# A change to a kernel

A Trainium2 kernel in Tile. Each change is traced through the code before it is run; then its result is given, and at the end why.

## The inputs

From the reference program:

~~~python
D_MODEL = 1024
BATCH = 1
SEQ = 1024
DEPTH = 2
DEC_BATCH = 8
DEC_SEQ = 1
PAST_LEN = 4096
PAGE_SIZE = 128
N_META = 16
N_A_LAYERS = DEPTH // 2
N_B_LAYERS = DEPTH - N_A_LAYERS
NORM_EPS = 1e-6
GDN_HEADS = 8
GDN_DK = 128
GDN_DV = 128
GDN_CONV = 4
GDN_CHUNK = 64
GDN_KEY = GDN_HEADS * GDN_DK
GDN_VAL = GDN_HEADS * GDN_DV
GDN_QKV = 2 * GDN_KEY + GDN_VAL
GDN_IN = GDN_QKV + GDN_VAL + 2 * GDN_HEADS
MLA_HEADS = 8
MLA_Q_LORA = 384
MLA_KV_LORA = 256
MLA_NOPE = 128
MLA_ROPE = 64
MLA_V = 128
MLA_SCALE = 1.0 / math.sqrt(MLA_NOPE + MLA_ROPE)
ROPE_THETA = 10000.0
Q_BLOCK = 128
D_FF = 2816
FFN_CONV = 3
kernel_name = 'yoco_gdn_mla_convffn_step'
~~~

The reference program's inputs, by name, type and shape:

~~~text
x_prompt: float32 [1, 1024, 1024]
x_sample: float32 [8, 1, 1024]
state_delta_S: float32 [1, 8, 8, 128, 128]
state_delta_conv: float32 [1, 8, 3, 3072]
state_ffn_conv: float32 [2, 8, 2, 5632]
cache_kv_latent: float32 [320, 128, 256]
cache_k_rope: float32 [320, 128, 64]
page_table: int32 [8, 32]
meta_tokens: float32 [16, 1024]
a_norm_pre: float32 [1, 1024]
a_norm_post: float32 [1, 1024]
a_w_in: float32 [1, 1024, 4112]
a_conv_w: float32 [1, 4, 3072]
a_log: float32 [1, 8]
a_dt_bias: float32 [1, 8]
a_out_norm: float32 [1, 128]
a_w_out: float32 [1, 1024, 1024]
kv_norm: float32 [1024]
kv_w_a: float32 [1024, 320]
kv_a_norm: float32 [256]
kv_w_uk: float32 [256, 8, 128]
kv_w_uv: float32 [256, 8, 128]
b_norm_pre: float32 [1, 1024]
b_norm_post: float32 [1, 1024]
b_w_q_a: float32 [1, 1024, 384]
b_q_a_norm: float32 [1, 384]
b_w_q_b: float32 [1, 384, 1536]
b_w_out: float32 [1, 1024, 1024]
f_norm_pre: float32 [2, 1024]
f_norm_post: float32 [2, 1024]
f_w_up: float32 [2, 1024, 5632]
f_conv_w: float32 [2, 3, 5632]
f_conv_b: float32 [2, 5632]
f_w_down: float32 [2, 2816, 1024]
~~~

## The kernel

This version passes the check below. Parts that the changes do not touch are left out, as marked.

~~~python
import heapq
import math
from contextlib import ExitStack
import numpy as np
import concourse.bass as bass
import concourse.tile as tile
from concourse import mybir
from concourse._compat import with_exitstack
F32 = mybir.dt.float32
F32R = mybir.dt.float32r
I32 = mybir.dt.int32
AF = mybir.ActivationFunctionType
# ... lines 13 to 16 left out
P = 128
D = 1024
KT = D // P
NS = 8
NM = 16
SEQ = 1024
NP = NM + SEQ
# ... lines 24 to 38 left out
PAST = 4096
PAGE = 128
CA = 0.4
CA0 = 0.65
CL = 1.25
# ... lines 44 to 55 left out
def tile_step(ctx: ExitStack, tc: tile.TileContext, I, O, stop=None):
# ... lines 57 to 81 left out
    mg = ctx.enter_context(tc.tile_pool(name="mm", bufs=2, space=PSUM))
# ... lines 83 to 85 left out
        return mg.tile([P, 512], F32, tag="mm", name=nm)
# ... lines 87 to 137 left out
    tiles.append((H - 1, 3))
# ... lines 139 to 145 left out
    with tc.tile_pool(name="init", bufs=2, reuse_waits="tile") as ip, \
            tc.tile_pool(name="initps", bufs=2, space=PSUM, reuse_waits="tile") as ipp:
# ... lines 148 to 194 left out
        PE.matmul(ps, wh, ah, start=start, stop=False)
        PE.matmul(ps, wh, al, start=False, stop=False)
# ... lines 197 to 200 left out
    def stat(pp, aps, n, dst, dim):
        sm = utile("st_sum")
        for k, a in enumerate(aps):
            sq = utile("st_sq") if k else sm
            A.activation(sq[:, :n], a, AF.Square)
            if k:
                V.tensor_tensor(sm[:, :n], sm[:, :n], sq[:, :n], op=ALU.add)
# ... lines 208 to 210 left out
    def boundary(pp, wide, c, wname, split=True, halves=False, store=False):
# ... lines 212 to 215 left out
        def add_sq(sm, k):
            sq = wide("sq") if k else sm
            A.activation(pair(sq), a_[:, k:k + 2, :], AF.Square)
            if k:
                V.tensor_tensor(sm[:, :2 * n], sm[:, :2 * n], sq[:, :2 * n], op=ALU.add)
# ... lines 221 to 256 left out
    def outp(w, src_d, groups, pool, p0, p1, first=False, skip=0, ob=4):
# ... lines 258 to 265 left out
        for gi, g in enumerate(groups):
            ws = nxt or prep(g)
            dq = (p1 - p0) * len(g) / tot
            for ci, c in enumerate(ORD):
# ... lines 270 to 272 left out
                for h, _ in g:
                    t = utile("of")
# ... lines 275 to 278 left out
                    hl.append((oh, ol))
# ... lines 280 to 292 left out
    def dump(nm):
        with tc.tile_pool(name="dump", bufs=1) as pool:
# ... lines 295 to 317 left out
    SP.dma_start(triu, I["c_triu"])
    stT = gp.tile([P, 24, 24], F32, name="stT")
    bt = gp.tile([C, NCK, H], F32, name="bt")
    nbt = gp.tile([C, NCK, H], F32, name="nbt")
    gc = gp.tile([C, NCK, H], F32, name="gc")
    egc = gp.tile([C, NCK, H], F32, name="egc")
    etl = gp.tile([C, NCK, H], F32, name="etl")
    eg8 = gp.tile([NS, H], F32, name="eg8")
    neg8 = gp.tile([NS, H], F32, name="neg8")
    be8 = gp.tile([NS, H], F32, name="be8")
    egB = gp.tile([P, NS, H], F32, name="egB")
    X = gp.tile([C, NCK, C], F32, name="X")
    Tt = gp.tile([P, NCK, 64], F32, name="Tt")
    kqz = gp.tile([P, NS * 64], F32, name="kqz")
    G.memset(X, 0.0)
    G.memset(Tt, 0.0)
    G.memset(kqz, 0.0)
    zp = es.enter_context(tc.tile_pool(name="gz", bufs=1, reuse_waits="tile"))
    hp = es.enter_context(tc.tile_pool(name="ghead", bufs=1, reuse_waits="tile"))
    rp = es.enter_context(tc.tile_pool(name="ggrp", bufs=2, reuse_waits="tile"))
    for g in range(6):
        srow = hp.tile([24, 512], F32, tag="Kh", name="srow", bufs=2)
        SP.dma_start(srow, I["state_delta_conv"][0, :, :, 512 * g:512 * g + 512].rearrange("s r c -> (s r) c"))
        ps = psA.tile([P, 512], F32, tag="g", name="psst")
        for j in range(4):
            PE.transpose(ps[:, 24 * j:24 * j + 24], srow[:, P * j:P * j + P], ident[:24, :24])
        V.tensor_copy(stT[:, 4 * g:4 * g + 4, :], ps[:, :96].rearrange("p (a b) -> p a b", b=24))
    SP.dma_start(O["s_delta_conv"][0, :, 0:2, :], I["state_delta_conv"][0, :, 1:3, :])
    def gates():
        yield 0.05
        for i in range(2):
            SP.dma_start(ud[i].rearrange("a b c -> a (b c)"), X[:NI].rearrange("p a b -> p (a b)")[:, 0:1024])
        scr = hp.tile([P, NCK * C], F32, tag="U", name="gscr", bufs=2)
        def part(o, n, w):
            return scr[:n, o:o + w]
        def gtile(o):
            return part(72 * o, C, 72).rearrange("p (a b) -> p a b", b=H)
        gmask = gtile(0)
        SP.dma_start(gmask, I["c_gmask"])
        dtb = part(288, P, H)
        SP.dma_start(dtb, I["a_dt_bias"][0].partition_broadcast(P))
        nea = part(296, P, H)
        SP.dma_start(nea, I["a_log"][0].partition_broadcast(P))
        A.activation(nea, nea, AF.Exp)
        V.tensor_scalar(nea, nea, -1.0, None, op0=ALU.mult)
        abT = hp.tile([2 * H, NS + PADT], F32, tag="KL", name="abT")
        G.memset(abT[:, T:], 0.0)
        wh, wl = wprep(wg, I["a_w_in"][0, :, 4096:4112].rearrange("(k p) m -> p k m", p=P), KT, 16, fold="a_pre",
                       out=lambda: hp.tile([P, KT * 16], F32R, tag="E", name="wab", bufs=2))
        for c, (t0, n) in enumerate(CH):
            yield 0.25 + 0.15 * c
            ps = psA.tile([P, 512], F32, tag="g", name="psab")
            proj(ps[:16, :n], wh, wl, c)
            A.copy(abT[:, t0:t0 + n], ps[:16, :n])
        def softplus_g(g, x, tmp):
            V.tensor_scalar(tmp, x, -1.0, None, op0=ALU.mult)
            V.tensor_tensor(tmp, tmp, x, op=ALU.min)
            A.activation(tmp, tmp, AF.Exp)
            V.tensor_scalar(tmp, tmp, 1.0, None, op0=ALU.add)
            A.activation(tmp, tmp, AF.Ln)
            V.scalar_tensor_tensor(g, x, 0.0, tmp, op0=ALU.max, op1=ALU.add)
        yield 0.6
        gt = gtile(1)
        ps = psA.tile([P, NCK, 16], F32, tag="g", name="psabt")
        for k in range(NCK):
            PE.transpose(ps[:C, k, :], abT[:, NS + C * k:NS + C * k + C], ident[:16, :16])
        ps8 = psA.tile([P, 16], F32, tag="g", name="psab8")
        PE.transpose(ps8[:NS, :], abT[:, 0:NS], ident[:16, :16])
        xa = gtile(2)
        tmp = gtile(3)
        V.tensor_tensor(xa, ps[:C, :, 0:8], dtb[:C].unsqueeze(1).to_broadcast([C, NCK, H]), op=ALU.add)
        softplus_g(gt, xa, tmp)
        V.tensor_tensor(gt, gt, nea[:C].unsqueeze(1).to_broadcast([C, NCK, H]), op=ALU.mult)
        V.tensor_tensor(gt, gt, gmask, op=ALU.mult)
        x8 = part(304, NS, H)
        t8 = part(312, NS, H)
        V.tensor_tensor(x8, ps8[:NS, 0:8], dtb[:NS], op=ALU.add)
        softplus_g(eg8, x8, t8)
        V.tensor_tensor(eg8, eg8, nea[:NS], op=ALU.mult)
        A.activation(eg8, eg8, AF.Exp)
# ... lines 398 to 404 stand in the diff
        ps1 = psA.tile([P, NCK, H], F32, tag="g", name="psgl")
        PE.matmul(ps1[:C], ones[:C, :C], gt, start=True, stop=True)
        V.tensor_tensor(etl, ps1[:C], gc, op=ALU.subtract)
        A.activation(etl, etl, AF.Exp)
        A.activation(egc, gc, AF.Exp)
        for t, x in ((bt, ps[:C, :, 8:16]), (be8, ps8[:NS, 8:16])):
            A.activation(t, x, AF.Exp, scale=-1.0)
# ... lines 412 to 418 stand in the diff
        V.tensor_copy(gcT, ps[:NCK * H, :])
        SP.dma_start(gcd, gcT)
# ... lines 421 to 430 stand in the diff
    live = {}
    def inproj(n0, n1, p0, p1):
        units = [(n, c) for n in range(n0, n1) for c in range(3)]
        if n0 == 0:
            units = [(n, c) for c in range(3) for n in range(2)] + units[6:]
        for i, (n, c) in enumerate(units):
            h, ti = tiles[n]
            hd = heads[h]
            tl = 8 * ti + h
            t0, m = CH[c]
            yield p0 + (p1 - p0) * i / len(units)
            if c == 0:
                prep(n)
                if ti == 3:
                    if h < H - 1:
                        y = zp.tile([P, T], F32, tag="z", name="z")
                    else:
                        y = hp.tile([P, T], F32, tag="Kh", name="z", bufs=2)
                    hd["z"] = y
                else:
                    if ti == 1:
                        hd["cs"] = rp.tile([P, 3, 11], F32, tag="cs", name="cs")
                    y = hd["qkv"[ti]] = hp.tile([P, 32 + PADT], F32, tag="qkv", name="qkv"[ti], bufs=6)
                live[n] = prepped.pop(n) + (y, None)
            wh, wl, y, last = live[n]
            ps = mtile("psu")
            proj(ps[:, :m], wh, wl, c)
            if c == 0:
                prep(n + 1)
            if ti == 3:
                A.copy(y[:, t0:t0 + m], ps[:, :m])
                if c == 2:
                    silu(y)
                continue
            cs = hd["cs"]
            u = utile("u")
            if c == 0:
                us = u[:, 0:32].rearrange("p (s r) -> p s r", r=4)
                G.tensor_copy(us[:, :, 0:3], stT[:, tl, :].rearrange("p (s r) -> p s r", r=3))
                G.memset(u[:, 32:35], 0.0)
                V.tensor_copy(us[:, :, 3], ps[:, 0:NS])
                A.copy(u[:, 35:35 + m - NS], ps[:, NS:m])
                G.tensor_copy(cs[:, ti, 0:8], us[:, :, 3])
                L, o = 32 + m - NS, 0
            else:
                G.tensor_copy(u[:, 0:3], last)
                A.copy(u[:, 3:3 + m], ps[:, :m])
                L, o = m, 24 + t0
            last = u[:, L:L + 3]
            live[n] = wh, wl, y, last
            if c == 2:
                G.tensor_copy(cs[:, ti, 8:11], last)
            A.activation(y[:, o:o + L], u[:, 0:L], AF.Copy, scale=acv[:, tl:tl + 1])
            for j in range(1, 4):
                V.scalar_tensor_tensor(y[:, o:o + L], u[:, j:j + L], acv[:, 24 * j + tl:24 * j + tl + 1], y[:, o:o + L],
                                       op0=ALU.mult, op1=ALU.add)
            if c == 2:
                silu(y[:, :LC])
                G.memset(y[:, LC:], 0.0)
    def ck(t, k):
        return t[:, 32 + C * k:32 + C * k + C]
    def sum_sq(dst, ps, g):
        sq = rp.tile([C, P], F32, tag="sq", name="sq")
        for i in range(3):
            A.activation(sq, ps[:C, i, :], AF.Square, accum_out=dst[:, 3 * g + i:3 * g + i + 1])
    def chunks(h, p0, p1):
        pos = lambda f: p0 + (p1 - p0) * f
        yield pos(0.0)
        hd = heads[h]
        kt = hd["k"]
        E = hd["E"] = hp.tile([C, NCK, C], F32, tag="E", name="E", bufs=2)
        Kh = hp.tile([C, NCK, P], F32, tag="Kh", name="Kh", bufs=2)
        U = hp.tile([C, NCK, C], F32, tag="U", name="U", bufs=2)
        ssk = rp.tile([C, NCK], F32, tag="ssk", name="ssk")
        ssq = rp.tile([C, NCK], F32, tag="ssq", name="ssq")
        egl = hd["egl"] = rp.tile([P, NCK], F32, tag="egl", name="egl")
        GCs = []
        for g in range(3):
            gs = slice(3 * g, 3 * g + 3)
            yield pos(0.02 + 0.10 * g)
            GC = rp.tile([P, 3, C], F32, tag="GC", name="GC", bufs=3)
            GCs.append(GC)
# ... lines 513 to 524 left out
            rk = rp.tile([C, 3], F32, tag="rk", name="rk")
            rsqrt(rk, ssk[:, gs], 1.0, C)
            V.tensor_tensor(Kh[:, gs, :], ps[:C], bc(rk, [C, 3, P]), op=ALU.mult)
            yield pos(0.07 + 0.10 * g)
# ... lines 529 to 532 left out
            yield pos(0.10 + 0.10 * g)
# ... lines 534 to 539 left out
        yield pos(0.32)
# ... lines 541 to 547 left out
        xs = rp.tile([3 * NI, 11, 32], F32, tag="xs", name="xs", bufs=1)
        SP.dma_start(xs, I["c_eye3"])
        yield pos(0.325)
        qt, vt = hd["q"], hd["v"]
        for g in range(3):
            gs = slice(3 * g, 3 * g + 3)
            yield pos(0.33 + 0.04 * g)
# ... lines 555 to 564 left out
        frq = hd["frq"] = rp.tile([C, NCK], F32, tag="frq", name="frq")
        frq2 = hd["frq2"] = rp.tile([C, NCK], F32, tag="frq2", name="frq2")
# ... lines 567 to 569 left out
        yield pos(0.45)
# ... lines 571 to 573 left out
        csT = rp.tile([11, 3, P], F32, tag="qkv8", name="csT")
# ... lines 575 to 580 left out
        qkv8 = hd["qkv8"] = rp.tile([NS, 3, P], F32, tag="qkv8", name="qkv8")
        A.copy(qkv8, ps[:NS])
        for j in range(31):
            yield pos(0.46 + 0.14 * j / 31)
            m, nr = 31 - j, j // 3 + 1
            tm = rp.tile([3 * NI, 176], F32, tag="tm", name="tm")
# ... lines 587 to 596 left out
        yield pos(0.72)
# ... lines 598 to 602 left out
        for g in range(3):
            yield pos(0.795 + 0.012 * g)
            psr[g] = psA.tile([P, 3, 64], F32, tag="g", name="psr")
            R[g] = rp.tile([P, 3, 64], F32, tag="R", name="R", bufs=3)
# ... lines 607 to 612 left out
        for g in range(3):
            gs = slice(3 * g, 3 * g + 3)
            yield pos(0.84 + 0.012 * g)
# ... lines 616 to 630 left out
        for g in range(3):
            yield pos(0.885 + 0.012 * g)
# ... lines 633 to 637 left out
        for g in range(3):
            gs = slice(3 * g, 3 * g + 3)
            yield pos(0.925 + 0.012 * g)
# ... lines 641 to 646 left out
        for g in range(3):
            gs = slice(3 * g, 3 * g + 3)
            yield pos(0.965 + 0.012 * g)
            KG = rp.tile([C, 3, P], F32, tag="KG", name="KG")
# ... lines 651 to 660 left out
    def recur(h, p0, p1):
        pos = lambda f: p0 + (p1 - p0) * f
        yield pos(0.0)
        hd = heads[h]
        qt, E, uB, KL, wT = hd["q"], hd["E"], hd["Vt"], hd["KL"], hd["wT"]
        frq, frq2, egl, qkv8 = hd["frq"], hd["frq2"], hd["egl"], hd["qkv8"]
        S = None
        done = []
        def turn():
            g, on = done.pop()
            ps = psA.tile([P, 3 * C], F32, tag="g", name="psot")
            for i in range(3):
                PE.transpose(ps[:, C * i:C * i + C], on[:, i, :], ident[:C, :C])
            n = 3 * C if g < 2 else NP - 6 * C
            o0 = NS + 3 * C * g
            og = rp.tile([P, 3 * P], F32, tag="on", name="og", bufs=1)
            V.scalar_tensor_tensor(og[:, :n], ps[:, :n], vc("a_out"), hd["z"][:, o0:o0 + n], op0=ALU.mult, op1=ALU.mult)
            SP.dma_start(og_d[h][:, o0:o0 + n], og[:, :n])
        Ss = hp.tile([P, NS, P], F32, tag="Ss", name="Ss")
        SP.dma_start(Ss, I["state_delta_S"][0, :, h].rearrange("s k v -> k s v"))
        for g in range(3):
            gs = slice(3 * g, 3 * g + 3)
            pso = psB.tile([P, 3, P], F32, tag="o", name="pso")
            for i in range(3):
                yield pos(0.7 * (3 * g + i) / 9)
                k = 3 * g + i
                if i == 2 and done:
                    turn()
                if S is None:
                    vn = uB[:, k, :]
                else:
                    p1_ = square()
                    PE.matmul(p1_[:C, :], wT[:, k, :], S, start=True, stop=True)
                    PE.matmul(pso[:C, i, :], ck(qt, k), S, start=True, stop=False)
                    vn = rp.tile([C, P], F32, tag="vn", name="vn")
                    V.scalar_tensor_tensor(vn, p1_[:C, :], nbt[:, k, h:h + 1], uB[:, k, :], op0=ALU.mult, op1=ALU.add)
                yield pos(0.7 * (3 * g + i + 0.5) / 9)
                p2 = square()
                PE.matmul(p2, KL[:, k, :], vn, start=True, stop=True)
                PE.matmul(pso[:C, i, :], E[:, k, :], vn, start=(S is None), stop=True)
                Sn = rp.tile([P, P], F32, tag="S", name="S")
                if S is None:
                    A.copy(Sn, p2)
                else:
                    V.scalar_tensor_tensor(Sn, S, egl[:, k:k + 1], p2, op0=ALU.mult, op1=ALU.add)
                S = Sn
            f = rp.tile([C, 3], F32, tag="f", name="f")
            sq = rp.tile([C, P], F32, tag="sq", name="sqo")
            for i in range(3):
                A.activation(sq, pso[:C, i, :], AF.Square, accum_out=f[:, i:i + 1])
            V.tensor_tensor(f, f, frq2[:, gs], op=ALU.mult)
            rsqrt(f, f, 1.0 / P, C)
            V.tensor_tensor(f, f, frq[:, gs], op=ALU.mult)
            on = rp.tile([C, 3, P], F32, tag="on", name="on", bufs=1)
            V.tensor_tensor(on, pso[:C], bc(f, [C, 3, P]), op=ALU.mult)
            done.append((g, on))
        SP.dma_start(O["p_delta_S"][0, 0, h], S)
        yield pos(0.72)
        sq = rp.tile([NS, 2, P], F32, tag="sq8", name="sq8", bufs=1)
        s2 = rp.tile([NS, 2], F32, tag="s28", name="s28")
        for i in range(2):
            A.activation(sq[:, i, :], qkv8[:, i, :], AF.Square, accum_out=s2[:, i:i + 1])
        rsqrt(s2, s2, 1.0, NS)
        V.tensor_scalar(s2[:, 0:1], s2[:, 0:1], DKS, None, op0=ALU.mult)
        V.tensor_tensor(qkv8[:, 0:2, :], qkv8[:, 0:2, :], bc(s2, [NS, 2, P]), op=ALU.mult)
        yield pos(0.75)
        ps = psA.tile([P, 2, NS], F32, tag="g", name="ps8t")
        for i in range(2):
            PE.transpose(ps[:, i, :], qkv8[:, i, :], ident[:NS, :NS])
        V.tensor_copy(kqz[:, 0:65 * 7 + 1:65], ps[:, 1, :])
        V.tensor_copy(kqz[:, 32:32 + 65 * 7 + 1:65], ps[:, 0, :])
        yield pos(0.82)
        turn()
        p8 = square()
        for s in range(NS):
            PE.matmul(p8[:64, :], kqz[:, 64 * s:64 * s + 64], Ss[:, s, :], start=(s == 0), stop=(s == NS - 1))
        vn = rp.tile([NS, P], F32, tag="vn", name="vn8")
        V.scalar_tensor_tensor(vn, p8[0:NS, :], neg8[:, h:h + 1], qkv8[:, 2, :], op0=ALU.mult, op1=ALU.add)
        V.tensor_scalar(vn, vn, be8[:, h:h + 1], None, op0=ALU.mult)
        vd = dp.tile([NS, P], F32, tag="vd", name="vd", bufs=2)
# ... lines 741 to 747 stand in the diff
        V.tensor_tensor(sq[:, 0, :], qkv8[:, 0, :], qkv8[:, 1, :], op=ALU.mult)
        V.tensor_reduce(qk, sq[:, 0, :], axis=AX.X, op=ALU.add)
        V.scalar_tensor_tensor(o8, vn, qk, o8, op0=ALU.mult, op1=ALU.add)
        A.activation(sq[:, 0, :], o8, AF.Square, accum_out=qk)
        rsqrt(qk, qk, 1.0 / P, NS)
        V.tensor_scalar(o8, o8, qk, None, op0=ALU.mult)
        for s in range(NS):
            if s % 2 == 0:
                yield pos(0.9 + 0.01 * s)
# ... lines 757 to 763 stand in the diff
        V.scalar_tensor_tensor(og8, ps, vc("a_out"), hd["z"][:, 0:NS], op0=ALU.mult, op1=ALU.mult)
        SP.dma_start(og_d[h][:, 0:NS], og8)
    def merge(*streams):
        q = []
        for i, g in enumerate(streams):
            q.append((next(g), i, g))
        heapq.heapify(q)
        while q:
            _, i, g = heapq.heappop(q)
            try:
                heapq.heappush(q, (next(g), i, g))
            except StopIteration:
                pass
    def tail_a(p0, p1):
        nonlocal acc, ogp
        yield p0
        xs_["es"].close()
        acc = open_acc()
        ogp = esr.enter_context(tc.tile_pool(name="ogt", bufs=4, side="right", reuse_waits="tile"))
        yield from outp(w, og_d, (((0, None), (1, None)), ((2, wxt), (3, wxt))), ogp, p0, p1, True)
    def wxt():
        return ogp.tile([P, D], F32R, tag="wx", name="wx", bufs=4)
    def tail_c(p0, p1):
        yield p0
        yield from outp(w, og_d, (((4, None), (5, None)),), ogp, p0, p1)
    def tail_b(p0, p1):
        for bi, (t0, n) in enumerate(BLK):
            yield p0 + (p1 - p0) * bi / 9
            xt = hp.tile([P, D], F32, tag="U", name="xt", bufs=2)
            load_tokens(xt, bi)
            for k0 in range(0, KT, 3):
                q = min(3, KT - k0)
                px = psA.tile([P, 3, P], F32, tag="g", name="pxr")
                for k in range(q):
                    PE.transpose(px[:, k, :n], xt[:n, (k0 + k) * P:(k0 + k + 1) * P], ident[:n, :n])
                xo = rp.tile([P, 3, P], F32, tag="KG", name="xo")
                A.copy(xo[:, :q, :n], px[:, :q, :n])
                SP.dma_start(x_d[:, k0:k0 + q, t0:t0 + n], xo[:, :q, :n])
    acc = ogp = None
    esr = ExitStack()
    w = I["a_w_out"][0]
# ... lines 805 to 811 stand in the diff
    merge(*streams)
    if stop == "og":
        esr.close()
        xs_["acc"].close()
        es.close()
        for h in range(H):
            SP.dma_start(O["dbg"][h], og_d[h])
        return
    merge(outp(w, og_d, (((6, wxt), (7, wxt)),), ogp, 0.0, 1.0))
    esr.close()
    es.close()
    xh, xl = open_x("xf")
    def boundaries(wname):
        with ExitStack() as es:
            bp = es.enter_context(tc.tile_pool(name="bnd", bufs=1, reuse_waits="tile"))
            xp = es.enter_context(tc.tile_pool(name="bxr", bufs=2, reuse_waits="tile"))
            stp = es.enter_context(tc.tile_pool(name="bst", bufs=2, space=PSUM, reuse_waits="tile"))
            def wide(nm):
                if nm == "xr":
                    return [xp.tile([P, 768], F32, tag=nm, name=nm)]
                return bp.tile([P, 768], F32, tag=nm, name=nm, bufs=1 if nm[1].isdigit() else 2)
            for c in ORD:
                boundary(lambda nm: stp.tile([P, 512], F32, tag="st", name=nm), wide, c, wname, store=(c == 0))
    boundaries("a_post")
    if stop == "xa":
        dump("dbg")
        xs_["es"].close()
        xs_["acc"].close()
        return
    def ffn(l, last):
        GR = 2
        NG = NFT // GR
        with ExitStack() as es:
            def pool(nm, bufs, **kw):
                return es.enter_context(tc.tile_pool(name=nm, bufs=bufs, reuse_waits="tile", **kw))
            gp = pool("fg", 2 * GR)
            fp = pool("fconst", 1)
            fup = pool("fu", 2)
            dwp = pool("fdw", 2)
            sp = pool("fs", 2)
            dnp = pool("fdn", 4, space=PSUM)
            stp = pool("fst", 2, space=PSUM)
            LW = 24 + NP
            stT = fp.tile([P, 2 * NFT, 16], F32, name="fstT")
            for g in range(0, 2 * NFT, 8):
                q = min(8, 2 * NFT - g)
                srow = fup.tile([16, 8 * P], F32, tag=f"y{g // 8 % 2}", name="fsrow", bufs=1)
                SP.dma_start(srow[:, :P * q], I["state_ffn_conv"][l, :, :, P * g:P * (g + q)].rearrange("s r c -> (s r) c"))
                ps = stp.tile([P, 512], F32, tag="tr", name="fpst")
                for j in range(q):
                    PE.transpose(ps[:, 16 * j:16 * j + 16], srow[:, P * j:P * j + P], ident[:16, :16])
                V.tensor_copy(stT[:, g:g + q, :], ps[:, :16 * q].rearrange("p (a b) -> p a b", b=16))
            SP.dma_start(O["s_ffn_conv"][l, :, 0, :], I["state_ffn_conv"][l, :, 1, :])
            def up_begin(tl):
                wh, wl = wprep(wg, I["f_w_up"][l, :, P * tl:P * tl + P].rearrange("(k p) m -> p k m", p=P), KT, P,
                               fold=f"f_pre{l}")
                u = fup.tile([P, 26 + NP], F32, tag="u", name="fu")
                us = u[:, 0:24].rearrange("p (s r) -> p s r", r=3)
                G.tensor_copy(us[:, :, 0:2], stT[:, tl, :].rearrange("p (s r) -> p s r", r=2))
                G.memset(u[:, 24:26], 0.0)
                return wh, wl, u, us
            def up_mm(st, c):
                wh, wl, u, us = st
                t0, n = CH[c]
                ps = mtile("fps")
                proj(ps[:, :n], wh, wl, c)
                if c == 0:
                    V.tensor_tensor(us[:, :, 2], ps[:, 0:NS], RS[:, 0:NS], op=ALU.mult)
                    V.tensor_tensor(u[:, 26:26 + n - NS], ps[:, NS:n], RS[:, NS:n], op=ALU.mult)
                else:
                    V.tensor_tensor(u[:, 18 + t0:18 + t0 + n], ps[:, :n], RS[:, t0:t0 + n], op=ALU.mult)
            def up_end(st, tl, cs, slot):
                wh, wl, u, us = st
                G.tensor_copy(cs[:, slot, 0:8], us[:, :, 2])
                G.tensor_copy(cs[:, slot, 8:10], u[:, 24 + NP:26 + NP])
                y = fup.tile([P, LW], F32, tag=f"y{slot // GR}", name="fy", bufs=1)
                A.activation(y, u[:, 0:LW], AF.Identity, scale=fcv[:, l, 0, tl:tl + 1], bias=fcv[:, l, 3, tl:tl + 1])
                for j in range(1, 3):
                    V.scalar_tensor_tensor(y, u[:, j:j + LW], fcv[:, l, j, tl:tl + 1], y, op0=ALU.mult, op1=ALU.add)
                return y
# ... lines 892 to 956 left out
            def wide_f(nm):
# ... lines 958 to 962 left out
                return fup.tile([P, LW], F32, tag="u", name=nm) if nm == "sq" else fup.tile([P, LW], F32, tag="y" + nm[1], name=nm, bufs=1)
# ... lines 964 to 1046 left out
                st = wg.tile([P, KT * P], F32, tag="ws", name="ws", bufs=1).rearrange("p (k m) -> p k m", k=KT)
# ... lines 1048 to 1117 left out
    with ExitStack() as e2:
# ... lines 1119 to 1130 left out
        def heads_in(h, p0, p1):
# ... lines 1132 to 1135 left out
                st = wg.tile([P, KT * P], F32, tag="ws", name="ws", bufs=1).rearrange("p (k m) -> p k m", k=KT)
# ... lines 1137 to 1208 left out
            units.append((0.0, weights))
# ... lines 1210 to 1219 left out
        def attend():
            ot = {}
            def scores(h, i):
# ... lines 1223 to 1230 left out
                if step * npc < nk:
                    a = step * npc
                    pcs.append((a, nk - a, mtile("scx")[:nq, :nk - a]))
# ... lines 1234 to 1250 left out
                pp = sp.tile([C, NP], F32, tag="P", name="P")
# ... lines 1252 to 1295 left out
            for g in range(H * NCK + 1):
# ... lines 1297 to 1300 left out
                if prev is not None:
                    h, i = divmod(g - 1, NCK)
                    for k4 in range(0, i + 1, 4):
                        yield a + b * (0.5 + 0.5 * k4 / (i + 1))
                        queue.append(mix(h, i, k4, prev))
# ... lines 1306 to 1313 left out
    with ExitStack() as e2:
# ... lines 1315 to 1329 left out
        def cache_unit(b, gp):
            cg = []
            for gg in range(2):
                t = cpg.tile([P, 8 * KVL], F32, tag="cg", name="cg")
                G.indirect_dma_start(t, None, crows, bass.IndirectOffsetOnAxis(ap=idx[:, 2 * gp + gg, b:b + 1], axis=0))
                cg.append(t)
# ... lines 1336 to 1420 left out
            mm = dc.tile([NS, 32], F32, name="mm")
# ... lines 1422 to 1494 left out
def _consts():
# ... lines 1496 to 1506 left out
    pos = np.concatenate([np.full(NS, PAST, f), np.arange(NP, dtype=f)])
    inv = (10000.0 ** (-np.arange(32, dtype=f) / f(32))).astype(f)
    ang = (pos[:, None] * inv[None, :]).astype(f)
# ... lines 1510 to 1529 left out
    I, O, feed = {}, {}, {}
    for n, a in arrays.items():
        feed[f"in_{n}_dram"] = a
        I[n] = nc.dram_tensor(f"in_{n}_dram", a.shape, mybir.dt.from_np(a.dtype), kind="ExternalInput").ap()
# ... lines 1534 to 1539 left out
~~~

## The check

Each version is built for the chip and then run in the instruction-level simulator with its race detector on. The run must end, and the outputs must be finite and agree with the reference within bounds. A version can fail by a data race, a semaphore race, a deadlock, NaN or inf, wrong values, a read of memory that it has not written, or a refusal by the build. The simulator fills memory that was never written with NaN and refuses most reads of bytes that still belong to an earlier tile. Tile gives a tile its slot at its first write; tiles of one tag take their slots in the order in which the code first writes them, while other ready work may be reordered; a deadlock over slots is found when the kernel is built.

## Change 1, to the kernel above

~~~diff
--- before.py
+++ after.py
@@ -398,7 +398,6 @@
         V.tensor_scalar(neg8, eg8, -1.0, None, op0=ALU.mult)
         SP.dma_start(egd, eg8)
         SP.dma_start(egB, egd.rearrange("s h -> (s h)").partition_broadcast(P))
-        yield 0.68
         ps1 = psA.tile([P, NCK, H], F32, tag="g", name="psgc")
         PE.matmul(ps1[:C], triu, gt, start=True, stop=True)
         V.tensor_copy(gc, ps1[:C])
@@ -412,7 +411,6 @@
             V.tensor_scalar(t, t, 1.0, None, op0=ALU.add)
             V.reciprocal(t, t)
         V.tensor_scalar(nbt, bt, -1.0, None, op0=ALU.mult)
-        yield 0.73
         ps = psA.tile([P, C], F32, tag="g", name="psgct")
         PE.transpose(ps[:NCK * H, :], gc.rearrange("c k h -> c (k h)"), ident[:C, :C])
         gcT = part(320, NCK * H, C)
@@ -421,10 +419,11 @@
     def late_params():
         for l in range(2):
             for j in range(4):
-                yield 2.0 + 0.08 * (4 * l + j)
+                yield 2.0 + 0.16 * (4 * l + j)
                 frow = rp.tile([2 * NFT, P], F32, tag="tm", name="frow")
                 src = I["f_conv_w"][l, j] if j < 3 else I["f_conv_b"][l]
                 SP.dma_start(frow, src.rearrange("(t p) -> t p", p=P))
+                yield 2.1 + 0.16 * (4 * l + j)
                 pt = psA.tile([P, 2 * NFT], F32, tag="g", name="pfr")
                 PE.transpose(pt, frow, ident[:2 * NFT, :2 * NFT])
                 V.tensor_copy(fcv[:, l, j, :], pt)
@@ -741,7 +740,7 @@
         SP.dma_start(vd, vn)
         vr = hp.tile([P, NS, P], F32, tag="ins", name="vr")
         SP.dma_start(vr, vd.rearrange("s v -> (s v)").partition_broadcast(P).rearrange("p (s v) -> p s v", s=NS))
-        o8 = rp.tile([NS, P], F32, tag="vn", name="o8")
+        o8 = rp.tile([NS, 2 * P], F32, tag="sq8", name="o8", bufs=1)[:, :P]
         A.activation(o8, p8[32:32 + NS, :], AF.Copy)
         V.tensor_scalar(o8, o8, eg8[:, h:h + 1], None, op0=ALU.mult)
         qk = rp.tile([NS, 1], F32, tag="qk8", name="qk8")
@@ -757,7 +756,7 @@
             V.tensor_scalar(vr[:, s, :], vr[:, s, :], kqz[:, 65 * s:65 * s + 1], None, op0=ALU.mult)
             V.scalar_tensor_tensor(Ss[:, s, :], Ss[:, s, :], egB[:, s, h:h + 1], vr[:, s, :], op0=ALU.mult, op1=ALU.add)
         SP.dma_start(O["s_delta_S"][0, :, h].rearrange("s k v -> k s v"), Ss)
-        yield pos(1.07)
+        yield pos(1.25)
         ps = psA.tile([P, NS], F32, tag="g", name="pso8")
         PE.transpose(ps, o8, ident[:NS, :NS])
         og8 = rp.tile([P, NS], F32, tag="og8", name="og8")
@@ -805,7 +804,7 @@
     streams = [gates()]
     for h in range(H):
         streams.append(inproj(4 * h - (h > 0), 4 * h + 3, h, h + 1))
-        streams.append(chunks(h, h + max(CA0, 0.78 if h == 0 else 0), h + CA0 + CL))
+        streams.append(chunks(h, h + max(CA0, 0.65 if h == 0 else 0), h + CA0 + CL))
         streams.append(recur(h, h + CA0 + CL, h + CA0 + CL + RL))
     streams += [late_params(), inproj(len(tiles) - 1, len(tiles), H, H + 0.25), tail_a(H + 0.3, H + TA), tail_b(H + TX, H + TY),
                 tail_c(H + TA, H + TB)]
~~~

### Trace

1. The diff, hunk by hunk:
 - `gates()` loses `yield 0.68` before `psgc` (PSUM tag "g").
 - `gates()` loses `yield 0.73` before `psgct` (tag "g").
 - `late_params()` spaces its trips by 0.16 and gains a yield between the load of `frow` (tag "tm") and its transpose into `pt` (tag "g").
 - In `recur`, `o8` moves from tag "vn" to tag "sq8", shape [NS, 2 * P], `bufs=1`, sliced to `[:, :P]`.
 - The yield before `pso8` moves from `pos(1.07)` to `pos(1.25)`.
 - `chunks(0)` starts at 0.65 instead of 0.78.

2. The two dropped yields: does `chunks(0)` still find `gc`, `egc` and `etl` written in program order? The last remaining yield in the printed part of `gates` is `yield 0.6`. `merge` pops the smallest key, so the pop at 0.6 runs everything through `SP.dma_start(gcd, gcT)`. `chunks(0)` is popped first at 0.65, which is later. The order holds. PSUM use is the same sequence of "g" tiles, only less interleaved with other streams.

3. The earlier start of `chunks(0)`: `max(CA0, 0.65)` is 0.65, and the end is 0 + 0.65 + 1.25 = 1.9. It reads `hd["k"]` right after its first resume. `inproj(0, 3, 0, 1)` has 9 units at i/9. Units 0 to 5 cover n = 0 and 1 for c = 0, 1, 2, the last popped at 0.556, and unit 6 (n = 2) at 0.667. So `hd["k"]` exists at 0.65 if k is among the first two tiles; the line that orders `tiles` is left out. `hd["q"], hd["v"]` are fetched after `pos(0.325)` = 0.65 + 0.406 = 1.056, past unit 8 at 0.889.

4. `late_params`: can a held `frow` block the "tm" ring? Its windows are 2.0 to 2.1, 2.16 to 2.26, 2.32 to 2.42 and so on. `chunks(1)` runs from 1.65 to 2.9, so its 31 "tm" trips lie from 1.65 + 0.575 = 2.225 to about 2.4, and about six fall between 2.225 and 2.26. A later `tm` may then wait for `frow`, whose release needs only `PE.transpose(pt, frow, ...)`. That transpose needs the `frow` load and a "g" slot. No printed "g" tile first written inside the window is shown to need one of those `tm` tiles, though the trip's body is left out. No cycle is established here.

5. The `o8` move: who else owns tag "sq8"? In the same `recur`, after `yield pos(0.72)`, stands `sq = rp.tile([NS, 2, P], F32, tag="sq8", name="sq8", bufs=1)`. Both tiles come from `rp`, use the same tag, and have one buffer. Each takes 256 fp32, or 1024 bytes, per partition, so the shape itself is fine.

6. Head 0 by hand: `sq` takes the only slot at its first write, `A.activation(sq[:, i, :], qkv8[:, i, :], AF.Square, ...)` with i = 0, then i = 1. Next `o8` needs the slot at `A.activation(o8, p8[32:32 + NS, :], AF.Copy)`. Is `sq` finished by then? No. After `o8` and `qk` come `V.tensor_tensor(sq[:, 0, :], qkv8[:, 0, :], qkv8[:, 1, :], op=ALU.mult)`, `V.tensor_reduce(qk, sq[:, 0, :], ...)` and `A.activation(sq[:, 0, :], o8, AF.Square, accum_out=qk)`. The name `sq` is not rebound between; the inner `sq` with tag "sq" precedes it.

7. Can reordering clear it? The multiply and the reduce do not read `o8`, so they may be moved ahead. The final Square does read `o8`, and writes `sq`. The slot of `sq` is released only after all its accessors, that Square included. The Square waits for `o8` to be written (and scaled); `o8`'s first write waits for the slot. That is a closed cycle inside one head, independent of timing, engine choice and the other streams. Under the old tag "vn" the two tiles had separate slots, so no such wait existed.

8. The `pos(1.25)` yield only delays `pso8` and holds `o8`, `Ss` and `hd["z"]` longer. Whether that reaches into head 1's `sq8` at its `pos(0.72)` depends on `RL`, which is left out. Head 0 already fails to get past step 7, so it does not alter the result.

9. Weighing: steps 2 and 3 show no fault on the printed lines, and step 4 leaves a possibility only. The cycle of steps 6 and 7 is certain on every schedule, and is met during slot allocation, before any simulated access could race or read stale bytes. The forecast is a slot deadlock on tag "sq8", found when the kernel is built.

Verdict before the run: it deadlocks (chance of passing: 2 in 100).

### Result

The version deadlocked.

~~~text
DeadlockException: Deadlock detected!
Tile KG_2867 (needed by I-2868, InstTensorTensor from kernel.py::650) is waiting for a slot of tag 'KG' (without tag= or offset=, a tile's tag is its name) of pool 'ggrp' (bufs=2); all of that tag's slots are held by KG_2836, KG_2854.
Tile GC_3691 (needed by I-3692, InstDMACopy from kernel.py::512) is waiting for a slot of tag 'GC' (without tag= or offset=, a tile's tag is its name) of pool 'ggrp' (bufs=3); all of that tag's slots are held by GC_2626, GC_2771, GC_2921.
Tile o8_2440 (needed by I-2441, InstActivation from kernel.py::744) is waiting for a slot of tag 'sq8' of pool 'ggrp' (bufs=1); all of that tag's slots are held by sq8_2344.
Tile z_2715 (needed by I-2748, InstTensorCopy from kernel.py::460) is waiting for a slot of tag 'z' (without tag= or offset=, a tile's tag is its name) of pool 'gz' (bufs=1); all of that tag's slots are held by z_1643.
Tile ws_3272 (needed by I-3273, InstDMACopy from kernel.py::132) is waiting for a slot of tag 'ws' (without tag= or offset=, a tile's tag is its name) of pool 'w' (bufs=1); all of that tag's slots are held by ws_2988.
Tile psu_2893 (needed by I-2894, InstMatmult from kernel.py::195) is waiting for a slot of tag 'mm' of pool 'mm' (bufs=2); all of that tag's slots are held by psu_2716, psu_2804.
Tile wh_2991 (needed by I-2993, InstTensorCopy from kernel.py::127) is waiting for a slot of tag 'wh' (without tag= or offset=, a tile's tag is its name) of pool 'w' (bufs=2); all of that tag's slots are held by wh_2490, wh_2744.
Tile frow_2950 (needed by I-2951, InstDMACopy from kernel.py::425) is waiting for a slot of tag 'tm' of pool 'ggrp' (bufs=2); all of that tag's slots are held by frow_2552, frow_2792.
Tile xs_4095 (needed by I-4096, InstDMACopy from kernel.py::548) is waiting for a slot of tag 'xs' (without tag= or offset=, a tile's tag is its name) of pool 'ggrp' (bufs=1); all of that tag's slots are held by xs_3040.
[cut]
~~~

## Trying a fix

Steps 6 and 7 hold: `o8_2440`, needed by I-2441 (InstActivation, line 744), waits for the one slot of tag 'sq8' in 'ggrp', held by `sq8_2344`, the tile `sq`. The half `sq[:, 1, :]` is never read, so `o8` can live there; the message is cut.

~~~diff
--- before.py
+++ after.py
@@ -741,5 +741,5 @@
         vr = hp.tile([P, NS, P], F32, tag="ins", name="vr")
         SP.dma_start(vr, vd.rearrange("s v -> (s v)").partition_broadcast(P).rearrange("p (s v) -> p s v", s=NS))
-        o8 = rp.tile([NS, 2 * P], F32, tag="sq8", name="o8", bufs=1)[:, :P]
+        o8 = sq[:, 1, :]
         A.activation(o8, p8[32:32 + NS, :], AF.Copy)
         V.tensor_scalar(o8, o8, eg8[:, h:h + 1], None, op0=ALU.mult)
~~~

With one tile there is no second owner of 'sq8' to wait for. `sq[:, 1, :]` takes only a discarded Square before `o8`, and the later accesses by name of `sq` stay in half 0. No space is added. The tile now lives until the transpose after `pos(1.25)`; the next head wants 'sq8' at its own `pos(0.72)`, likely later, though `RL` is left out. A second cycle over 'tm', 'z' or 'g', hidden so far, is the main risk. Chance of passing: 78 in 100.

The patched version passed the check.

The pass confirms that `o8 = sq[:, 1, :]` cures the fault, in the simulator and not on a chip. The change's hunks stay, and `o8` remains off tag "vn" and in the "sq8" slot; what goes is its separate tile. The dropped yields and the new spacing passed only together with it, so none is proven alone. A tag of its own for `o8` would also break the cycle, at the price of more space.

## Why change 1 failed

The deciding rule is Tile's own: tiles of one tag share its `bufs` slots, and a slot is freed only after every access to its tile. Before the change the old tag "vn" kept `o8` out of the slot of `sq`, so the final Square could read one and write the other. The other listed waits are likely pile-up behind this one, since the repair touches none of them.

On a chip. The build stops while the instructions are being ordered, so no program exists and nothing reaches a chip.

The trace in hindsight. Steps 6 and 7 decided it, and they hold. One clause is false: step 8 says that the `pos(1.25)` yield holds `Ss` longer, but the last use of `Ss`, its DMA to `O["s_delta_S"]`, stands before that yield, so of the three it names `o8` and `hd["z"]` are held longer. Step 3 rested on the left-out order of `tiles`, step 4 on the left-out body of the 31 trips, step 8 on the unprinted `RL`. The patched version differs from the failing one in the `o8` line alone, so its pass shows that the dropped yields, the start at 0.65, the `late_params` spacing and `pos(1.25)` together pass the check beside the repaired `o8`. A wait on 'tm' behind held `frow` tiles does appear in the message, though the waiting tile is another `frow` and not one of the trips' tiles that step 4 considered. It is likely a consequence, since the patched version keeps that code.

To carry over. When a new tile is put on an existing tag, look at the tiles that hold the tag's slots at its first write. If each of them still has an access that depends, directly or through other instructions, on that first write, no slot can be freed and the build deadlocks. With `bufs=1` one such tile is enough.
